# GLA stage: the per-level decayed query product moves from the vector engine to GpSimd, beside the key product

A Trainium2 kernel in raw Bass, reviewed for correctness before it was run.

## The reference

~~~python
import math
import jax
import jax.numpy as jnp
from jax import lax
import numpy as np
D_MODEL = 1024
BATCH = 1
SEQ = 1024
DEPTH = 1
PLE_DIM = 256
D_MIX = D_MODEL
GLA_WIDTH = D_MIX // 2
GDN_WIDTH = D_MIX - GLA_WIDTH
GLA_HEADS = 4
GLA_DV = GLA_WIDTH // GLA_HEADS
GLA_DK = GLA_DV // 2
GLA_GATE_RANK = 16
GLA_GATE_NORM = 16.0
GDN_HEADS = 4
GDN_DK = GDN_WIDTH // GDN_HEADS
GDN_DV = GDN_WIDTH // GDN_HEADS
GDN_QKV = 2 * GDN_HEADS * GDN_DK + GDN_HEADS * GDN_DV
CONV_WIDTH = 4
CHUNK = 64
N_EXPERTS = 32
TOP_K = 4
D_FF = D_MODEL
SWIGLU_LIMIT = 7.0
SWIGLU_ALPHA = 1.702
MOE_BLOCK = 128
EPS = 1e-6
IN_SPLITS = (GLA_HEADS * GLA_DK, GLA_HEADS * GLA_DK, GLA_WIDTH, GLA_WIDTH, GLA_GATE_RANK,
             GDN_QKV, GDN_WIDTH, GDN_HEADS, GDN_HEADS)
D_IN = 2 * GLA_HEADS * GLA_DK + 2 * GLA_WIDTH + GLA_GATE_RANK + GDN_QKV + GDN_WIDTH + 2 * GDN_HEADS
kernel_name = 'hybrid_gla_gdn_moe_ple_block'
def rmsnorm(x, g):
    xf = x.astype(jnp.float32)
    y = xf * lax.rsqrt(jnp.mean(xf * xf, axis=-1, keepdims=True) + EPS)
    return (y * g.astype(jnp.float32)).astype(x.dtype)
def l2norm(t):
    return t * lax.rsqrt(jnp.sum(t * t, axis=-1, keepdims=True) + EPS)
def to_chunks(t):
    B, S, H, d = t.shape
    return t.reshape(B, S // CHUNK, CHUNK, H, d).transpose(0, 3, 1, 2, 4).astype(jnp.float32)
def to_chunks_scalar(t):
    B, S, H = t.shape
    return t.reshape(B, S // CHUNK, CHUNK, H).transpose(0, 3, 1, 2).astype(jnp.float32)
def from_chunks(o):
    B, H, N, C, d = o.shape
    return o.transpose(0, 2, 3, 1, 4).reshape(B, N * C, H, d)
def causal_dwconv(x, w):
    K, Ch = w.shape
    return lax.conv_general_dilated(x, w[:, None, :].astype(x.dtype), window_strides=(1,),
                                    padding=[(K - 1, 0)], dimension_numbers=('NWC', 'WIO', 'NWC'),
                                    feature_group_count=Ch)
def gla_chunked(q, k, v, log_a):
    C = q.shape[-2]
    causal = jnp.tril(jnp.ones((C, C), bool))[:, :, None]
    def step(S, inp):
        q_c, k_c, v_c, a_c = inp
        b = jnp.cumsum(a_c, axis=-2)
        diff = b[..., :, None, :] - b[..., None, :, :]
        dec = jnp.exp(jnp.where(causal, diff, -jnp.inf))
        attn = jnp.einsum('bhid,bhjd,bhijd->bhij', q_c, k_c, dec)
        o = (jnp.einsum('bhid,bhde->bhie', q_c * jnp.exp(b), S)
             + jnp.einsum('bhij,bhje->bhie', attn, v_c))
        b_last = b[..., -1:, :]
        S = (jnp.exp(b_last)[..., 0, :, None] * S
             + jnp.einsum('bhjd,bhje->bhde', k_c * jnp.exp(b_last - b), v_c))
        return S, o
    B, H = q.shape[:2]
    S0 = jnp.zeros((B, H, q.shape[-1], v.shape[-1]), jnp.float32)
    xs = tuple(jnp.moveaxis(t, 2, 0) for t in (q, k, v, log_a))
    _, o = lax.scan(step, S0, xs)
    return jnp.moveaxis(o, 0, 2)
def gated_delta_chunked(q, k, v, g, beta):
    C = q.shape[-2]
    dv = v.shape[-1]
    strict = jnp.tril(jnp.ones((C, C), bool), -1)
    causal = jnp.tril(jnp.ones((C, C), bool))
    b = jnp.cumsum(g, axis=-1)
    diff = b[..., :, None] - b[..., None, :]
    kk = jnp.einsum('bhnid,bhnjd->bhnij', k, k)
    L = jnp.where(strict, beta[..., :, None] * jnp.exp(jnp.where(strict, diff, 0.0)) * kk, 0.0)
    eye = jnp.eye(C, dtype=jnp.float32)
    rhs = jnp.concatenate([beta[..., None] * v, (beta * jnp.exp(b))[..., None] * k], axis=-1)
    sol = lax.linalg.triangular_solve(eye + L, rhs, left_side=True, lower=True, unit_diagonal=True)
    u, w = sol[..., :dv], sol[..., dv:]
    qk = jnp.einsum('bhnid,bhnjd->bhnij', q, k)
    a_qk = jnp.where(causal, jnp.exp(jnp.where(causal, diff, 0.0)) * qk, 0.0)
    q_dec = q * jnp.exp(b)[..., None]
    k_dec = k * jnp.exp(b[..., -1:] - b)[..., None]
    chunk_dec = jnp.exp(b[..., -1])
    def step(S, inp):
        u_c, w_c, q_c, k_c, a_c, d_c = inp
        delta = u_c - jnp.einsum('bhcd,bhde->bhce', w_c, S)
        o = jnp.einsum('bhcd,bhde->bhce', q_c, S) + jnp.einsum('bhij,bhje->bhie', a_c, delta)
        S = d_c[..., None, None] * S + jnp.einsum('bhcd,bhce->bhde', k_c, delta)
        return S, o
    B, H = q.shape[:2]
    S0 = jnp.zeros((B, H, q.shape[-1], dv), jnp.float32)
    xs = tuple(jnp.moveaxis(t, 2, 0) for t in (u, w, q_dec, k_dec, a_qk, chunk_dec))
    _, o = lax.scan(step, S0, xs)
    return jnp.moveaxis(o, 0, 2)
def moe_ffn(xn, w_router, b_router, w_gate_up, b_gate_up, w_down, b_down):
    B, S, D = xn.shape
    T = B * S
    A = T * TOP_K
    xt = xn.reshape(T, D)
    logits = (xt @ w_router + b_router).astype(jnp.float32)
    top_logit, top_e = lax.top_k(logits, TOP_K)
    gates = jax.nn.softmax(top_logit, axis=-1)
    flat_e = top_e.reshape(A).astype(jnp.int32)
    order = jnp.argsort(flat_e)
    e_sorted = flat_e[order]
    tok_sorted = order // TOP_K
    gate_sorted = gates.reshape(A)[order]
    counts = jnp.zeros((N_EXPERTS,), jnp.int32).at[flat_e].add(1)
    padded = (counts + MOE_BLOCK - 1) // MOE_BLOCK * MOE_BLOCK
    start = jnp.cumsum(counts) - counts
    pad_end = jnp.cumsum(padded)
    pad_start = pad_end - padded
    dest = pad_start[e_sorted] + jnp.arange(A, dtype=jnp.int32) - start[e_sorted]
    n_blocks = -(-A // MOE_BLOCK) + N_EXPERTS
    x_pad = jnp.zeros((n_blocks * MOE_BLOCK, D), xn.dtype).at[dest].set(xt[tok_sorted])
    block_e = jnp.minimum(jnp.searchsorted(pad_end, jnp.arange(n_blocks, dtype=jnp.int32) * MOE_BLOCK,
                                           side='right'), N_EXPERTS - 1)
    def expert_block(args):
        xb, e = args
        hgu = xb @ w_gate_up[e] + b_gate_up[e]
        gate, up = jnp.split(hgu, 2, axis=-1)
        gate = jnp.minimum(gate, SWIGLU_LIMIT)
        up = jnp.clip(up, -SWIGLU_LIMIT, SWIGLU_LIMIT)
        act = (up + 1.0) * gate * jax.nn.sigmoid(SWIGLU_ALPHA * gate)
        return act @ w_down[e] + b_down[e]
    y_pad = lax.map(expert_block, (x_pad.reshape(n_blocks, MOE_BLOCK, D), block_e))
    y_sorted = y_pad.reshape(n_blocks * MOE_BLOCK, D)[dest]
    y = jnp.zeros((T, D), y_sorted.dtype).at[tok_sorted].add(
        y_sorted * gate_sorted[:, None].astype(y_sorted.dtype))
    return y.reshape(B, S, D)
def setup_inputs(seed: int = 0) -> dict:
    key = jax.random.key(seed)
    ks = jax.random.split(key, 24)
    f32 = jnp.float32
    def nrm(k, shape, scale):
        return jax.random.normal(k, shape, f32) * scale
    def gain(k, shape):
        return 1.0 + 0.02 * jax.random.normal(k, shape, f32)
    dt = jnp.exp(jax.random.uniform(ks[9], (DEPTH, GDN_HEADS), f32, math.log(1e-3), math.log(1e-1)))
    return {
        'x': nrm(ks[0], (BATCH, SEQ, D_MODEL), 1.0),
        'p': nrm(ks[1], (DEPTH, BATCH, SEQ, PLE_DIM), 1.0),
        'g_mix': gain(ks[2], (DEPTH, D_MODEL)),
        'w_in': nrm(ks[3], (DEPTH, D_MODEL, D_IN), D_MODEL ** -0.5),
        'w_gla_gate': nrm(ks[4], (DEPTH, GLA_GATE_RANK, GLA_HEADS * GLA_DK), GLA_GATE_RANK ** -0.5),
        'b_gla_gate': nrm(ks[5], (DEPTH, GLA_HEADS * GLA_DK), 0.1),
        'g_gla_out': gain(ks[6], (DEPTH, GLA_DV)),
        'w_conv': nrm(ks[7], (DEPTH, CONV_WIDTH, GDN_QKV), CONV_WIDTH ** -0.5),
        'gdn_a_log': jnp.log(jax.random.uniform(ks[8], (DEPTH, GDN_HEADS), f32, 1.0, 16.0)),
        'gdn_dt_bias': dt + jnp.log(-jnp.expm1(-dt)),
        'g_gdn_out': gain(ks[10], (DEPTH, GDN_DV)),
        'w_out': nrm(ks[11], (DEPTH, D_MIX, D_MODEL), D_MIX ** -0.5),
        'g_moe': gain(ks[12], (DEPTH, D_MODEL)),
        'w_router': nrm(ks[13], (DEPTH, D_MODEL, N_EXPERTS), D_MODEL ** -0.5),
        'b_router': nrm(ks[14], (DEPTH, N_EXPERTS), 0.01),
        'w_gate_up': nrm(ks[15], (DEPTH, N_EXPERTS, D_MODEL, 2 * D_FF), D_MODEL ** -0.5),
        'b_gate_up': nrm(ks[16], (DEPTH, N_EXPERTS, 2 * D_FF), 0.01),
        'w_down': nrm(ks[17], (DEPTH, N_EXPERTS, D_FF, D_MODEL), D_FF ** -0.5),
        'b_down': nrm(ks[18], (DEPTH, N_EXPERTS, D_MODEL), 0.01),
        'g_ple_in': gain(ks[19], (DEPTH, D_MODEL)),
        'w_ple_gate': nrm(ks[20], (DEPTH, D_MODEL, D_MODEL), D_MODEL ** -0.5),
        'w_ple_proj': nrm(ks[21], (DEPTH, PLE_DIM, D_MODEL), PLE_DIM ** -0.5),
        'g_ple_post': gain(ks[22], (DEPTH, D_MODEL)),
        'g_final': gain(ks[23], (D_MODEL,)),
    }
def reference(x, p, g_mix, w_in, w_gla_gate, b_gla_gate, g_gla_out, w_conv, gdn_a_log, gdn_dt_bias,
              g_gdn_out, w_out, g_moe, w_router, b_router, w_gate_up, b_gate_up, w_down, b_down,
              g_ple_in, w_ple_gate, w_ple_proj, g_ple_post, g_final):
    B, S, D = x.shape
    split_idx = np.cumsum(IN_SPLITS)[:-1].tolist()
    h = x
    for i in range(DEPTH):
        n = rmsnorm(h, g_mix[i])
        proj = n @ w_in[i]
        gq, gk, gv, gr, glr, dqkv, dz, da, db = jnp.split(proj, split_idx, axis=-1)
        log_a = jax.nn.log_sigmoid((glr @ w_gla_gate[i] + b_gla_gate[i]).astype(jnp.float32)) / GLA_GATE_NORM
        o_gla = gla_chunked(
            to_chunks(gq.reshape(B, S, GLA_HEADS, GLA_DK).astype(jnp.float32) * GLA_DK ** -0.5),
            to_chunks(gk.reshape(B, S, GLA_HEADS, GLA_DK)),
            to_chunks(gv.reshape(B, S, GLA_HEADS, GLA_DV)),
            to_chunks(log_a.reshape(B, S, GLA_HEADS, GLA_DK)))
        o_gla = rmsnorm(from_chunks(o_gla), g_gla_out[i]).reshape(B, S, GLA_WIDTH) * jax.nn.silu(gr)
        qkv = jax.nn.silu(causal_dwconv(dqkv, w_conv[i]))
        dq = qkv[..., :GDN_HEADS * GDN_DK].reshape(B, S, GDN_HEADS, GDN_DK).astype(jnp.float32)
        dk = qkv[..., GDN_HEADS * GDN_DK:2 * GDN_HEADS * GDN_DK].reshape(B, S, GDN_HEADS, GDN_DK).astype(jnp.float32)
        dv = qkv[..., 2 * GDN_HEADS * GDN_DK:].reshape(B, S, GDN_HEADS, GDN_DV)
        dq = l2norm(dq) * GDN_DK ** -0.5
        dk = l2norm(dk)
        g_dec = -jnp.exp(gdn_a_log[i].astype(jnp.float32)) * jax.nn.softplus(
            (da + gdn_dt_bias[i]).astype(jnp.float32))
        beta = jax.nn.sigmoid(db.astype(jnp.float32))
        o_gdn = gated_delta_chunked(to_chunks(dq), to_chunks(dk), to_chunks(dv),
                                    to_chunks_scalar(g_dec), to_chunks_scalar(beta))
        o_gdn = rmsnorm(from_chunks(o_gdn), g_gdn_out[i]).reshape(B, S, GDN_WIDTH) * jax.nn.silu(dz)
        mixed = jnp.concatenate([o_gla, o_gdn], axis=-1).astype(h.dtype)
        h = h + mixed @ w_out[i]
        h = h + moe_ffn(rmsnorm(h, g_moe[i]), w_router[i], b_router[i], w_gate_up[i], b_gate_up[i],
                        w_down[i], b_down[i])
        pe = rmsnorm(p[i] @ w_ple_proj[i], g_ple_post[i])
        gate = jax.nn.sigmoid(rmsnorm(h, g_ple_in[i]) @ w_ple_gate[i])
        h = h + gate * pe
    return rmsnorm(h, g_final)
_drawn_inputs = setup_inputs
def setup_inputs(seed=0):
    import zlib
    import numpy as np
    out = dict(_drawn_inputs(seed))
    spreads = {}
    factors = {'b_gate_up': 8.0,
     'b_down': 8.0,
     'g_ple_in': 21.683,
     'g_ple_post': 21.101,
     'g_final': 8.476}
    for name, (base, spread) in spreads.items():
        noise = np.random.default_rng([zlib.crc32(name.encode()), seed]).standard_normal(out[name].shape)
        drawn = base * np.exp(spread * noise) if base else spread * noise
        out[name] = jnp.asarray(drawn.astype(out[name].dtype))
    for name, factor in factors.items():
        out[name] = (out[name] * factor).astype(out[name].dtype)
    return out
~~~

## The kernel before

This version passed the check below.

Parts that the change does not touch are left out, as marked.

~~~python
from contextlib import ExitStack, contextmanager
import numpy as np
import concourse.bass as bass
from concourse import mybir
F32 = mybir.dt.float32
F32R = mybir.dt.float32r
BF16 = mybir.dt.bfloat16
I32 = mybir.dt.int32
U32 = mybir.dt.uint32
ALU = mybir.AluOpType
ACT = mybir.ActivationFunctionType
AX = mybir.AxisListType
P = 128
T, D = 1024, 1024
NT, KT = T // P, D // P
C = 64
NC = T // C
NH = 4
GK = 64
PLE = 256
E, TOPK, FF = 32, 4, 1024
EPS = 1e-6
HALF = 512
C_GQK, C_GV, C_GR, C_GLR, C_QKV, C_DZ, C_DAB = 0, 512, 1024, 1536, 1552, 3088, 3600
NQKV = 12
TAPS = 4
CAP = 192
ROUNDS = -(-T // CAP)
Y_FIRST, Y_ROUND = (E + 1) * CAP, E * CAP
PASSES = ((192, 2), (182, 1), (174, 1), (168, 1), (158, 1), (152, 2), (146, 3), (142, 2), (134, 6), (128, 3), (124, 2),
          (120, 2), (116, 2), (112, 2), (108, 2))
NARROW = sum(ranks for columns, ranks in PASSES if columns > P)
SQ = 32
QUARTERS = P // SQ
PIECE = D // QUARTERS
BLOCKS, BLOCKS_NARROW = CAP // SQ, P // SQ
LEVELS = 6
K_ID, K_TRI, K_CHUNK, K_HALF, K_STRICT, K_ONES, K_LEVEL = 0, 128, 256, 384, 640, 768, 896
K_IOTA = K_LEVEL + LEVELS * P
K_TOK = K_IOTA + CAP
K_E = K_TOK + 2 * NT
K_SPARE = K_E + E
K_BLOCK = K_SPARE + E
K_QUARTER = K_BLOCK + P // 32
K_FOLD = K_QUARTER + 1
K_END = K_FOLD + P
R_MIX, R_PLE, R_BG, R_GLA, R_GDN, R_CONV = 0, 8, 16, 18, 19, 20
R_END = R_CONV + TAPS * NQKV
# ... lines 49 to 74 left out
def stage_signals(nc, stage):
    sems = []
    def sem(name):
        sems.append(nc.alloc_semaphore(name=f"{stage}_{name}"))
# ... lines 79 to 82 left out
IN_PIECES = [("gqk", 0), ("gqk", 1), ("small", 0)] + [("qkv", j) for j in range(NQKV)]
IN_PIECES += [(kind, j) for kind in ("gv", "gr", "dz") for j in range(NH)] + [("gqk", 2), ("gqk", 3)]
Y, GN, BETA, BN, EBN, KDS, BKE, SP, AB = range(9)
# ... lines 86 to 88 left out
def project(nc, g, sem):
    KINDS = IN_PIECES
    EARLY = 3
    UNITS = [(i, h) for h in range(2) for i in range(EARLY)] + [(i, h) for i in range(EARLY, len(KINDS)) for h in range(2)]
    BANKS, RING_W = 4, 3
    SMALL, FIRST_QKV, FIRST_BACK = KINDS.index(("small", 0)), KINDS.index(("qkv", 0)), KINDS.index(("gv", 0))
    last_unit = {i: UNITS.index((i, 1)) for i in range(len(KINDS))}
    BACK = [u for u, (i, _) in enumerate(UNITS) if KINDS[i][0] in ("gv", "gr", "dz")]
    with ExitStack() as ph:
        def sb(name, shape, dt=F32):
            return ph.enter_context(nc.sbuf_tensor(name, shape, dt))
# ... lines 100 to 107 left out
        ps = ph.enter_context(nc.psum_tensor("project_psum", [P, 8, HALF], F32))
# ... lines 109 to 143 left out
        def _(sp):
# ... lines 145 to 169 left out
            for t in range(4, NT):
                x_tile(t)
                if t == 4:
                    piece(2)
            for i in range(3, len(KINDS)):
                piece(i)
        @block.gpsimd
        def _(pool):
            pool.memset(g.gqkT[:, 0, 0:P + HALF], 0.0).then_inc(blank, 1)
            pool.wait_ge(run_sum, 2)
            for n, (level, p) in enumerate(LEVEL_STEPS):
                at = g.qkvT[:, NQKV - 2 + n % 2, :]
                if n >= 2:
                    pool.wait_ge(dist_out[n % 2], 16 * (n // 2))
                first, second = block_halves(at, level)
                b_first, b_second = block_halves(g.b[:, p, :], level)
                middle = block_middle(g.b[:, p, :], level)
                pool.tensor_tensor(first, middle, b_first, ALU.subtract).then_inc(dist_made, 1)
                pool.tensor_tensor(second, b_second, middle, ALU.subtract).then_inc(dist_made, 1)
                pool.wait_ge(dist_made, 2 * n + 2)
                pool.dma_start(g.dist_dram[n], at).then_inc(dist_out[n % 2], 16)
            for s in dist_out:
                pool.wait_ge(s, 16 * len(LEVEL_STEPS) // 2).then_inc(dist_all, 1)
            for n, u in enumerate(BACK):
                i, h = UNITS[u]
# ... lines 195 to 204 left out
            for s in rows_out:
                pool.wait_ge(s, 16 * len(BACK) // 2)
        @block.tensor
        def _(pe):
# ... lines 209 to 268 left out
            pe.wait_ge(blank, 1)
            keep_running(pe, ps[:, 2, :], g.gqkT[:, 0, :], 7)
            pe.wait_ge(ident_in, 16)
            for t in range(4):
                turn_tile(t)
                if t >= 1:
                    keep_running(pe, ps[:, 2, :], g.gqkT[:, 0, :], 1)
            pe.wait_ge(par_in, 16 * 6)
            pe.transpose(ps[:, 5, 0:R_END], par_rows[:], g.k[0:R_END, K_ID:K_ID + R_END]).then_inc(par_turned, 1)
# ... lines 278 to 281 left out
            turn_tile(NT - 1)
            for u in range(EARLY, len(UNITS)):
                unit(u)
                if u == last_unit[SMALL] + 1:
# ... lines 286 to 295 left out
        def _(act):
# ... lines 297 to 381 left out
            for u, (i, h) in enumerate(UNITS):
# ... lines 383 to 386 left out
                if kind == "gqk":
                    act.activation(g.gqkT[:, j, cols], src, ACT.Copy,
                                   scale=GK ** -0.5 if j < 2 else 1.0).then_inc(emptied, 1)
                elif kind == "small":
# ... lines 391 to 409 left out
                else:
# ... lines 411 to 415 left out
                    act.copy(across[:, n % 2], src).then_inc(emptied, 1)
                if u == last_unit[i] and i + RING_W < len(KINDS):
                    split(i + RING_W)
                n = u - BACK[0]
                if 0 <= n <= len(BACK):
                    if n == 0:
                        conv_sigmoid(NQKV - 1)
# ... lines 423 to 432 left out
        def _(dve):
# ... lines 434 to 500 left out
            HEAD_STEPS = {4: head_y_of, 6: head_decay, 9: head_keep, 11: head_beta}
# ... lines 502 to 513 left out
                        dve.wait_ge(tap_done, TAPS * j + tap)
                        dve.scalar_tensor_tensor(out=acc[j % 2], in0=seen, scalar=col, in1=acc[j % 2],
                                                 op0=ALU.mult, op1=ALU.add).then_inc(tap_done, 1)
                split(FIRST_QKV + 3 + j)
                if j == 0:
                    gate_running_sums()
                dve.wait_ge(sig_done, j + 1)
                if j == NQKV - 2:
                    dve.wait_ge(dist_all, 2)
                dve.tensor_tensor(g.qkvT[:, j, :], acc[j % 2], sg, ALU.mult).then_inc(silu_done, 1)
                if j in HEAD_STEPS:
                    HEAD_STEPS[j]()
            def l2_scale(j):
                dve.wait_ge(l2_root, 2 * (j + 1))
                dve.reciprocal(rt[j % 2], rt[j % 2]).then_inc(l2_inv, 1)
                dve.wait_ge(l2_inv, j + 1)
                dve.scalar_tensor_tensor(out=g.qkvT[:, j, :], in0=g.qkvT[:, j, :], scalar=P ** -0.5 if j < NH else 1.0,
                                         in1=rt[j % 2], op0=ALU.mult, op1=ALU.mult).then_inc(l2_done, 1)
            def gate_product(m):
                n = 2 * NH + m
                dve.wait_ge(gate_sig, m + 1)
                dve.wait_ge(rows_out[n % 2], 16 * (n // 2))
                dve.tensor_tensor(rows[n % 2], ps[:, 6 + n % 2, :], gsig[n % 2], ALU.mult).then_inc(gate_kept, 1)
            ahead = FIRST_BACK + 3
            for j in range(6):
                l2_scale(j)
                if j % 2 == 1:
                    split(ahead + j // 2)
            for m in range(4 * NH):
                if m % 2 == 0 and ahead + 3 + m // 2 < len(KINDS):
                    split(ahead + 3 + m // 2)
                if m < 2:
                    l2_scale(6 + m)
                gate_product(m)
def w_in_pieces(w_in):
    first = {"gqk": C_GQK, "qkv": C_QKV, "gv": C_GV, "gr": C_GR, "dz": C_DZ}
    small = np.zeros((D, P), np.float32)
    small[:, 0:16], small[:, 32:40] = w_in[0, :, C_GLR:C_GLR + 16], w_in[0, :, C_DAB:C_DAB + 8]
    cols = [small if kind == "small" else w_in[0, :, first[kind] + j * P:first[kind] + (j + 1) * P] for kind, j in IN_PIECES]
    return np.ascontiguousarray(np.concatenate(cols, axis=1).reshape(KT, P, -1, P).transpose(2, 1, 0, 3).reshape(-1, P, D))
LEVEL_STEPS = [(l, p) for l in range(LEVELS) for p in range(2)]
def block_halves(ap, level):
    m = 1 << level
    v = ap.rearrange("p (a i) -> p a i", i=2 * m)
    return v[:, :, 0:m], v[:, :, m:2 * m]
def block_middle(ap, level):
    m = 1 << level
    return ap.rearrange("p (a i) -> p a i", i=2 * m)[:, :, m - 1:m].to_broadcast([P, T // (2 * m), m])
def gla(nc, g, sem):
    STEPS = [("diag", p) for p in range(2)] + LEVEL_STEPS
    DISTS = 4
    with ExitStack() as ph:
        def sb(name, shape, dt=F32):
            return ph.enter_context(nc.sbuf_tensor(name, shape, dt))
        b = g.b
        A = sb("gla_scores", [P, NH, NT, C])
        cut = sb("gla_level_masks", [P, 1 + LEVELS, C])
        dist = sb("gla_dist", [P, DISTS, T])
        Q = sb("gla_q_level", [P, 2, T])
        K = sb("gla_k_level", [P, 2, T])
        qe = sb("gla_q_decayed", [P, NH, T])
        kdn = sb("gla_k_decayed", [P, NT, 2 * P])
        S = sb("gla_states", [P, 2, NC, P])
        dec = sb("gla_chunk_decay", [P, 2, NC])
        stat = sb("gla_stat", [P, 2, NT, NH])
        gate = sb("gla_gate_in", [P, 2, HALF])
        on = sb("gla_out_normed", [P, 2, HALF])
        ps = ph.enter_context(nc.psum_tensor("gla_psum", [P, 8, HALF], F32))
        gv_in, gate_in = sem("gv_in"), [sem(f"gate_in{i}") for i in range(2)]
        zeroed, decay_done, q_done, k_done = sem("zeroed"), sem("level_decay"), sem("q_level"), sem("k_level")
        rest_zeroed, blanked = sem("rest_zeroed"), sem("level_rows_zeroed")
        masks_done, dist_in = sem("level_masks"), [sem(f"distances_in{i}") for i in range(DISTS)]
        score_done, kept = sem("scores"), sem("scores_kept")
        edge_exp, chunk_exp, qe_done, last_dist, kd_done = sem("edge_exp"), sem("chunk_exp"), sem("q_decayed"), sem("last_dist"), sem("k_decayed")
        k_turned, k_natural, added, state_done = sem("k_turned"), sem("k_natural"), sem("state_added"), sem("state_done")
        out_done, squares, roots, inverses, normed, o_turned, o_kept = (sem(n) for n in ("out", "out_squares", "out_roots", "out_inverse", "out_normed", "out_turned", "out_kept"))
        ident = g.k[:, K_ID:K_ID + P]
        block = ph.enter_context(nc.Block())
        def bank_of(step, parity):
            return 2 * (step % 4) + parity
        @block.sync
        def _(sp):
            for n in range(2, len(STEPS)):
                if n >= 2 + DISTS:
                    sp.wait_ge(q_done, n - 1 - DISTS)
                    sp.wait_ge(k_done, n - 1 - DISTS)
                sp.dma_start(dist[:, n % DISTS, :], g.dist_dram[n - 2]).then_inc(dist_in[n % DISTS], 16)
                if n == 1 + DISTS:
                    sp.dma_start(g.gv[:], g.gv_dram.rearrange("(t p) d -> p t d", p=P)).then_inc(gv_in, 16)
            for t in range(NT):
                if t >= 2:
                    sp.wait_ge(normed, NH * (t - 1))
                sp.dma_start(gate[:, t % 2, :], g.gates_dram[0].rearrange("(t p) d -> t p d", p=P)[t]).then_inc(gate_in[t % 2], 16)
        @block.gpsimd
        def _(pool):
            pool.memset(A[:], 0.0).then_inc(zeroed, 1)
            for n in range(2, len(STEPS)):
                level, p = STEPS[n]
                pool.wait_ge(decay_done, n - 1)
                if n >= 4:
                    pool.wait_ge(score_done, 2 * (n - 1))
                else:
                    pool.wait_ge(blanked, 2 * (n - 1))
                pool.tensor_tensor(block_halves(K[:, n % 2, :], level)[0], block_halves(g.gqkT[:, 2 + p, :], level)[0],
                                   block_halves(dist[:, n % DISTS, :], level)[0], ALU.mult).then_inc(k_done, 1)
            pool.memset(qe[:], 0.0).then_inc(rest_zeroed, 1)
            pool.memset(S[:, :, 0, :], 0.0).then_inc(rest_zeroed, 1)
        @block.tensor
        def _(pe):
            for n, (level, p) in enumerate(STEPS):
                if n >= 2:
                    pe.wait_ge(q_done, n - 1)
                    pe.wait_ge(k_done, n - 1)
                if n >= 4:
                    pe.wait_ge(kept, 2 * (n - 3))
                for parity in range(2):
                    rows = slice(GK * parity, GK * (parity + 1))
                    for c in range(NC):
                        t, r = c // 2, c % 2
                        cols = slice(c * C, (c + 1) * C)
                        kk, qq = (g.gqkT[rows, 2 + p, cols], g.gqkT[rows, p, cols]) if level == "diag" else (K[rows, n % 2, cols], Q[rows, n % 2, cols])
                        mm = pe.matmul(ps[C * r:C * (r + 1), bank_of(n, parity), t * C:(t + 1) * C], kk, qq, start=True, stop=True)
                    mm.then_inc(score_done, 1)
                if n == 1:
                    keep_running(pe, ps[:, 7, :], g.k, 7)
            pe.wait_ge(kept, 22)
            keep_running(pe, ps[:, 4, :], g.k, 3)
            for q in range(4):
                p, half = q // 2, q % 2
                pe.wait_ge(kd_done, p + 1)
                pe.wait_ge(kept, 2 * len(STEPS) - 2 * (1 - p))
                for i in range(4):
                    t = 4 * half + i
                    mm = pe.transpose(ps[:, q, i * P:(i + 1) * P], K[:, p, t * P:(t + 1) * P], ident)
                mm.then_inc(k_turned, 1)
            keep_running(pe, ps[:, 4, :], g.k, 2)
            def update(c):
                t, r = c // 2, c % 2
                rows = slice(C * r, C * (r + 1))
                if c == 0:
                    pe.wait_ge(k_natural, 4)
                    pe.wait_ge(gv_in, 16)
                if c >= 4:
                    pe.wait_ge(state_done, 2 * (c - 3))
                for h in range(NH):
                    p, e = h // 2, h % 2
                    mm = pe.matmul(ps[GK * e:GK * (e + 1), c % 4, p * P:(p + 1) * P], kdn[rows, t, p * P + GK * e:p * P + GK * (e + 1)],
                                   g.gv[rows, t, h * P:(h + 1) * P], start=True, stop=True)
                mm.then_inc(added, 1)
            def output(t):
                if t >= 1:
                    pe.wait_ge(state_done, 2 * min(2 * t + 1, NC - 1))
                else:
                    pe.wait_ge(state_done, 2)
                    pe.wait_ge(qe_done, 4)
                if t >= 2:
                    pe.wait_ge(normed, NH * (t - 1))
                bank = 4 + t % 2
                for h in range(NH):
                    for r in range(2):
                        rows = slice(C * r, C * (r + 1))
                        pe.matmul(ps[rows, bank, h * P:(h + 1) * P], A[rows, h, t, :], g.gv[rows, t, h * P:(h + 1) * P],
                                  start=(h == 0), stop=False, skip_group_check=True)
                    for r in range(2):
                        mm = pe.matmul(ps[C * r:C * (r + 1), bank, h * P:(h + 1) * P], qe[:, h, t * P + C * r:t * P + C * (r + 1)],
                                       S[:, h // 2, 2 * t + r, :], start=False, stop=(h == NH - 1), skip_group_check=True)
                mm.then_inc(out_done, 1)
            def turn_out(t):
                pe.wait_ge(normed, NH * (t + 1))
                if t >= 2:
                    pe.wait_ge(o_kept, t - 1)
                for h in range(NH):
                    mm = pe.transpose(ps[:, 6 + t % 2, h * P:(h + 1) * P], on[:, t % 2, h * P:(h + 1) * P], ident)
                mm.then_inc(o_turned, 1)
            for c in range(4):
                update(c)
            for t in range(NT):
                output(t)
                for c in (2 * t + 4, 2 * t + 5):
                    if c < NC - 1:
                        update(c)
                if t >= 1:
                    turn_out(t - 1)
            turn_out(NT - 1)
        @block.scalar
        def _(act):
            for r in range(2):
                rows, cols = slice(C * r, C * (r + 1)), slice(C * r, C * (r + 1))
                act.copy(cut[rows, 0, :], g.k[rows, K_ID:K_ID + P][:, cols]).then_inc(masks_done, 1)
                act.copy(cut[rows, 1:, :], g.k[rows, K_LEVEL:K_LEVEL + LEVELS * P].rearrange("p (l c) -> p l c", c=P)[:, :, cols]).then_inc(masks_done, 1)
            for n in range(2, len(STEPS)):
                act.wait_ge(dist_in[n % DISTS], 16 * ((n - 2) // DISTS + 1))
                act.activation(dist[:, n % DISTS, :], dist[:, n % DISTS, :], ACT.Exp, scale=1.0 / 16).then_inc(decay_done, 1)
                if n < 4:
                    for what in (Q, K):
                        act.activation(what[:, n % 2, :], g.k[:, 0:T], ACT.Copy, scale=0.0).then_inc(blanked, 1)
            act.activation(dec[:], b[:].rearrange("p a (c i) -> p a c i", i=C)[:, :, :, C - 1], ACT.Exp, scale=1.0 / 16).then_inc(chunk_exp, 1)
            for p in range(2):
                act.wait_ge(last_dist, p + 1)
                act.activation(Q[:, p, :], Q[:, p, :], ACT.Exp, scale=1.0 / 16).then_inc(chunk_exp, 1)
            act.wait_ge(q_done, len(STEPS) - 2)
            act.wait_ge(k_done, len(STEPS) - 2)
            for p in range(2):
                act.activation(dist[:, p, :], b[:, p, :], ACT.Exp, scale=1.0 / 16).then_inc(chunk_exp, 1)
            for q in range(4):
                p, half = q // 2, q % 2
                act.wait_ge(k_turned, q + 1)
                act.copy(kdn[:, 4 * half:4 * half + 4, p * P:(p + 1) * P], ps[:, q, :].rearrange("p (t c) -> p t c", t=4)).then_inc(k_natural, 1)
            for t in range(NT):
                act.wait_ge(out_done, t + 1)
                for h in range(NH):
                    act.activation(dist[:, 0, h * P:(h + 1) * P], ps[:, 4 + t % 2, h * P:(h + 1) * P], ACT.Square,
                                   accum_out=stat[:, 0, t, h:h + 1]).then_inc(squares, 1)
                act.wait_ge(squares, NH * (t + 1))
                act.activation(stat[:, 1, t, :], stat[:, 0, t, :], ACT.Sqrt, scale=1.0 / P, bias=g.eps[:, 0:1]).then_inc(roots, 1)
                if t >= 1:
                    act.wait_ge(o_turned, t)
                    act.activation(g.mixA[:, :, (t - 1) * P:t * P], ps[:, 6 + (t - 1) % 2, :].rearrange("p (h c) -> p h c", h=NH),
                                   ACT.Copy, scale=g.par[:, R_GLA:R_GLA + 1]).then_inc(o_kept, 1)
            act.wait_ge(o_turned, NT)
            act.activation(g.mixA[:, :, (NT - 1) * P:T], ps[:, 6 + (NT - 1) % 2, :].rearrange("p (h c) -> p h c", h=NH),
                           ACT.Copy, scale=g.par[:, R_GLA:R_GLA + 1]).then_inc(o_kept, 1)
        @block.vector
        def _(dve):
            def q_level(n):
                level, p = STEPS[n]
                dve.wait_ge(decay_done, n - 1)
                if n >= 4:
                    dve.wait_ge(score_done, 2 * (n - 1))
                else:
                    dve.wait_ge(blanked, 2 * (n - 2) + 1)
                dve.tensor_tensor(block_halves(Q[:, n % 2, :], level)[1], block_halves(g.gqkT[:, p, :], level)[1],
                                  block_halves(dist[:, n % DISTS, :], level)[1], ALU.mult).then_inc(q_done, 1)
            def keep(n):
                level, p = STEPS[n]
                mask = cut[:, 0 if level == "diag" else 1 + level, :]
                dve.wait_ge(score_done, 2 * n + 2)
                dve.copy_predicated(A[:, 2 * p:2 * p + 2].rearrange("p a t c -> p (a t) c"), mask.bitcast(I32).unsqueeze(1).to_broadcast([P, 2 * NT, C]),
                                    ps[:, bank_of(n, 0):bank_of(n, 1) + 1, :].rearrange("p a (t c) -> p (a t) c", t=NT)).then_inc(kept, 2)
            dve.wait_ge(masks_done, 4)
            dve.wait_ge(zeroed, 1)
            def last_distance(p):
                v = b[:, p, :].rearrange("p (a i) -> p a i", i=C)
                dve.wait_ge(score_done, 2 * len(STEPS) - 2 * (1 - p))
                dve.tensor_tensor(Q[:, p, :].rearrange("p (a i) -> p a i", i=C), v[:, :, C - 1:C].to_broadcast([P, NC, C]), v,
                                  ALU.subtract).then_inc(last_dist, 1)
            for n in range(len(STEPS)):
                keep(n)
                if n + 2 < len(STEPS):
                    q_level(n + 2)
                if n + 2 >= len(STEPS):
                    last_distance(n + 2 - len(STEPS))
            for p in range(2):
                dve.wait_ge(chunk_exp, 2 + p)
                dve.tensor_tensor(K[:, p, :], g.gqkT[:, 2 + p, :], Q[:, p, :], ALU.mult).then_inc(kd_done, 1)
            for p in range(2):
                dve.wait_ge(chunk_exp, 4 + p)
                dve.wait_ge(rest_zeroed, 2)
                for e in range(2):
                    rows = slice(GK * e, GK * (e + 1))
                    dve.tensor_tensor(qe[rows, 2 * p + e, :], g.gqkT[rows, p, :], dist[rows, p, :], ALU.mult).then_inc(qe_done, 1)
            def state(c):
                dve.wait_ge(added, c + 1)
                if c >= 1:
                    dve.wait_ge(state_done, 2 * c)
                for p in range(2):
                    dve.scalar_tensor_tensor(out=S[:, p, c + 1, :], in0=S[:, p, c, :], scalar=dec[:, p, c:c + 1],
                                             in1=ps[:, c % 4, p * P:(p + 1) * P], op0=ALU.mult, op1=ALU.add).then_inc(state_done, 1)
            def norm(t):
                dve.wait_ge(roots, t + 1)
                dve.reciprocal(stat[:, 1, t, :], stat[:, 1, t, :]).then_inc(inverses, 1)
                dve.wait_ge(inverses, t + 1)
                dve.wait_ge(gate_in[t % 2], 16 * (t // 2 + 1))
                if t >= 2:
                    dve.wait_ge(o_turned, t - 1)
                for h in range(NH):
                    cols = slice(h * P, (h + 1) * P)
                    dve.scalar_tensor_tensor(out=on[:, t % 2, cols], in0=ps[:, 4 + t % 2, cols], scalar=stat[:, 1, t, h:h + 1],
                                             in1=gate[:, t % 2, cols], op0=ALU.mult, op1=ALU.mult).then_inc(normed, 1)
            for c in range(4):
                state(c)
            for t in range(NT):
                norm(t)
                for c in (2 * t + 4, 2 * t + 5):
                    if c < NC - 1:
                        state(c)
def delta(nc, g, sem):
    with ExitStack() as ph:
        def sb(name, shape, dt=F32):
            return ph.enter_context(nc.sbuf_tensor("dn_" + name, shape, dt))
        G, H = NH * P, NH * C
        E_ = sb("pair_decay", [P, NT, G])
        LT = sb("lower_T", [P, NT, H])
        inv_T = sb("inv_T", [P, NT, H])
        inv = sb("inv", [P, NT, H])
        u = sb("u", [P, NT, G])
        cuts = sb("level_masks", [P, 1 + LEVELS, C])
        aqk = sb("scores_T", [P, NT, G])
        bk = sb("beta_k", [P, NT, G])
        tmp = sb("tmp", [P, 6, G])
        small, decS = g.small, g.decS
        S = sb("state", [P, 2, G])
        stat = sb("stat", [P, 2, NT, NH])
        first_root = sb("first_root", [P, 1])
        ps = ph.enter_context(nc.psum_tensor("dn_psum", [P, 8, HALF], F32))
        wT = E_
        half_rows = [slice(C * r, C * (r + 1)) for r in range(2)]
        ident, tri = g.k[:, K_ID:K_ID + P], g.k[:, K_TRI:K_TRI + P]
        def heads(ap):
            return ap.rearrange("p (h c) -> p h c", h=NH)
        def narrow(ap):
            return ap.rearrange("p (h c) -> p h c", h=NH)
        def mask(l):
            return cuts[:, l, :].unsqueeze(1).to_broadcast([P, NH, C])
        def w_bank(t):
            return 0 if t % 2 else 4
        def over(ap):
            return ap.unsqueeze(2).to_broadcast([P, NH, P])
        gate_in = [sem(f"gate_in{i}") for i in range(2)]
        scaled, rows_done, kq_done, kv_turned = sem("scaled_triangles"), sem("rows"), sem("kk_qk"), sem("kv_turned")
        row_exp, apart, pair_exp, prod, masked, qd_done, nat_done, v_done = (sem(n) for n in (
            "row_exp", "apart", "pair_exp", "products", "scores_masked", "q_decayed", "k_natural", "v_natural"))
        masks_done = sem("level_masks_ready")
        cut0, inv0, inv_turned = sem("first_cut"), sem("inv_T_first"), sem("inv_turned")
        cut, x_done, x_kept, z_done, z_used = (sem(n) for n in ("cut", "x_done", "x_kept", "z_done", "z_used"))
        sol_done, w_kept, u_kept = sem("sol_done"), sem("w_kept"), sem("u_kept")
        s_zero, ws_done, delta_done, upd_done, s_decayed, s_done = (sem(n) for n in (
            "state_zero", "ws_done", "delta", "update", "state_decayed", "state"))
        out_done, squares, roots, inverses, normed, o_turned, o_kept = (sem(n) for n in (
            "out", "out_squares", "out_roots", "out_inverse", "out_normed", "out_turned", "out_kept"))
        ROWS, QK, KN, VN = 0, 3, 4, 5
        BROW, KK = [7, 1], [6, 2]
        STEPS = [(l, t) for l in range(1, LEVELS) for t in range(NT)]
        NORM_GATE, NORM_ON = [4, 5], [2, 3]
        PAIRS = 2
        pair_heads = [range(2 * i, 2 * i + 2) for i in range(PAIRS)]
        pair_cols = [slice(2 * i * P, (2 * i + 2) * P) for i in range(PAIRS)]
        block = ph.enter_context(nc.Block())
        @block.sync
        def _(sp):
            sp.wait_ge(w_kept, 2 * NT)
            for t in range(NT):
                if t >= 2:
                    sp.wait_ge(normed, NH * (t - 1))
                for rows, other in (half_rows, half_rows[::-1]):
                    sp.dma_start(tmp[rows, NORM_GATE[t % 2], :], g.gates_dram[1].rearrange("(t p) d -> t p d", p=P)[t][other]).then_inc(gate_in[t % 2], 16)
        @block.gpsimd
        def _(pool):
            pool.memset(S[:, 0, :], 0.0).then_inc(s_zero, 1)
            pool.wait_ge(s_zero, 1)
            for r, rows in enumerate(half_rows):
                if r == 1:
                    pool.wait_ge(masks_done, 2)
# ... lines 867 to 870 left out
            for t in range(NT):
# ... lines 872 to 878 left out
                pool.tensor_tensor(narrow(inv_T[:, t, :]), mask(LEVELS), narrow(tmp[:, 5, 0:H]), ALU.subtract).then_inc(inv0, 1)
            for s, (l, t) in enumerate(STEPS):
                if s == 0:
                    pool.wait_ge(cut0, NT)
# ... lines 883 to 894 left out
        def _(pe):
# ... lines 896 to 928 left out
            N = len(STEPS)
            for s in range(N + 1):
                if s < N:
                    l, t = STEPS[s]
                    if s == 0:
                        pe.wait_ge(prod, 4 * NT)
# ... lines 935 to 939 left out
                if 1 <= s <= N:
                    q = s - 1
                    l, t = STEPS[q]
                    pe.wait_ge(x_kept, q + 1)
                    if q >= 2:
# ... lines 945 to 1013 left out
        def _(act):
# ... lines 1015 to 1020 left out
            for t in range(NT):
# ... lines 1022 to 1032 left out
                for h in range(NH):
                    act.activation(g.qkvT[:, 2 * NH + h, t * P:(t + 1) * P], ps[:, VN, h * P:(h + 1) * P], ACT.Copy,
                                   scale=small[:, BETA, t, h:h + 1]).then_inc(v_done, 1)
            for s in range(len(STEPS)):
                act.wait_ge(x_done, s + 1)
                if s >= 2:
# ... lines 1039 to 1061 left out
        def _(dve):
# ... lines 1063 to 1096 left out
            turn_first(NT - 1)
            for s, (l, t) in enumerate(STEPS):
                dve.wait_ge(z_done, s + 1)
                if s >= NT:
                    dve.wait_ge(inv_turned, s - NT + 1)
                dve.tensor_tensor(inv_T[:, t, :], inv_T[:, t, :], ps[:, 2 + s % 2, 0:H], ALU.subtract).then_inc(z_used, 1)
                if s >= 1 and STEPS[s - 1][0] < LEVELS - 1:
                    dve.wait_ge(z_used, s)
                    turn(STEPS[s - 1][1])
            for t in range(NT):
                dve.wait_ge(sol_done, 2 * t + 2)
# ... lines 1108 to 1143 left out
def route(nc, g, sem):
    with ExitStack() as ph:
        def sb(name, shape, dt=F32):
            return ph.enter_context(nc.sbuf_tensor("rt_" + name, shape, dt))
# ... lines 1148 to 1168 left out
        ps = ph.enter_context(nc.psum_tensor("rt_psum", [P, 8, HALF], F32))
# ... lines 1170 to 1211 left out
        def _(pe):
# ... lines 1213 to 1245 left out
            def router_sum(t):
                pe.wait_ge(parts_kept, t + 1)
                if t == 0:
                    pe.wait_ge(b_kept, 2)
                    pe.wait_ge(stacked, len(groups))
                else:
                    pe.wait_ge(logit_sb, t)
# ... lines 1253 to 1367 left out
RING_A = 7
# ... lines 1369 to 1379 left out
class Experts:
    GATE_UP = [(0, 1), (2, 3)]
    DOWN = [(4, 0), (4, CAP), (5, 0), (5, CAP), (6, 0), (6, CAP), (7, P), (7, P + CAP)]
    SPARE, LIST = 6, 7
    def __init__(self, nc, g, sem, ph):
        self.nc, self.g = nc, g
        def sb(name, shape, dt=F32):
            return ph.enter_context(nc.sbuf_tensor("ex_" + name, shape, dt))
# ... lines 1388 to 1412 left out
        self.ps = ph.enter_context(nc.psum_tensor("ex_psum", [P, 8, HALF], F32))
# ... lines 1414 to 1822 left out
def finish(nc, g, sem):
    with ExitStack() as ph:
        def sb(name, shape, dt=F32):
            return ph.enter_context(nc.sbuf_tensor("fi_" + name, shape, dt))
# ... lines 1827 to 1838 left out
        ps = ph.enter_context(nc.psum_tensor("fi_psum", [P, 8, HALF], F32))
# ... lines 1840 to 2099 left out
_INS = ["x", "p", "g_mix", "w_in", "w_gla_gate", "b_gla_gate", "g_gla_out", "w_conv", "gdn_a_log", "gdn_dt_bias", "g_gdn_out",
# ... lines 2101 to 2104 left out
def program(nc, arrays, out):
# ... lines 2106 to 2116 left out
    g.gates_dram = nc.dram_tensor("gates_dram", (2, T, HALF), F32).ap()
    g.dist_dram = nc.dram_tensor("distances_dram", (len(LEVEL_STEPS), P, T), F32).ap()
    g.gv_dram = nc.dram_tensor("gv_dram", (T, HALF), F32).ap()
    g.xn_dram = nc.dram_tensor("xn_dram", (T, D), F32).ap()
    g.y_dram = nc.dram_tensor("y_dram", (Y_FIRST + (ROUNDS - 1) * Y_ROUND, D), F32).ap()
    with ExitStack() as ctx:
        def sb(name, shape, dt=F32):
            return ctx.enter_context(nc.sbuf_tensor(name, shape, dt))
# ... lines 2125 to 2127 left out
        g.setup_done = ctx.enter_context(nc.semaphore("setup_done"))
        g.ple_in = ctx.enter_context(nc.semaphore("embedding_weights_in"))
        g.w_in_ring = [ctx.enter_context(nc.semaphore(f"expert_weights_in{i}")) for i in range(12)]
        with ExitStack() as mixed:
            with ExitStack() as mixers:
                g.dab = mixers.enter_context(nc.sbuf_tensor("dab", [P, NT, 8], F32))
                g.small = mixers.enter_context(nc.sbuf_tensor("head_small", [P, 9, NT, NH], F32))
                g.decS = mixers.enter_context(nc.sbuf_tensor("head_chunk_decay", [P, 2, NT, NH], F32))
                g.heads = mixers.enter_context(nc.sbuf_tensor("head_parameters", [P, 2, NH], F32))
                g.qkvT = mixers.enter_context(nc.sbuf_tensor("qkvT", [P, NQKV, T], F32))
                with ExitStack() as gl:
                    g.gqkT = gl.enter_context(nc.sbuf_tensor("gqkT", [P, 4, T], F32))
                    g.b = gl.enter_context(nc.sbuf_tensor("gla_b", [P, 2, T], F32))
                    with stage_signals(nc, "project") as sem:
                        project(nc, g, sem)
                    g.gv = gl.enter_context(nc.sbuf_tensor("gv", [P, NT, HALF], F32))
                    g.mixA = mixed.enter_context(nc.sbuf_tensor("mixed_gla", [P, NH, T], F32, side="right"))
                    with stage_signals(nc, "gla") as sem:
                        gla(nc, g, sem)
                g.mixB = mixed.enter_context(nc.sbuf_tensor("mixed_delta", [P, NH, T], F32, side="right"))
# ... lines 2148 to 2163 left out
            g.hot = routed.enter_context(nc.sbuf_tensor("hot", [P, NT, TOPK, E], F32))
            g.ring_b = routed.enter_context(nc.sbuf_tensor("weight_ring_b", [P, 12 - RING_A, 2 * D], F32))
# ... lines 2166 to 2172 left out
def kernel(**inputs):
# ... lines 2174 to 2183 left out
    for name, a in given.items():
        arrays[f"in_{name}"] = a
        aps[name] = nc.dram_tensor(f"in_{name}", a.shape, _mybir.dt.from_np(a.dtype), kind="ExternalInput").ap()
    out = nc.dram_tensor("out", (1, T, D), F32, kind="ExternalOutput").ap()
# ... lines 2188 to 2191 left out
~~~

## The change

The change takes the per-level query scaling out of the vector engine's score loop and issues it on GpSimd, just before the matching key scaling, which already runs there. Both products need the same decay tile and the same release of the two-slot `Q` and `K` buffers, so one set of waits can serve both. The vector engine is left with only the masked score copies and the final distances, which should shorten its part of the level loop. The arithmetic and the semaphore counts are meant to stay as they were.

~~~diff
--- before.py
+++ after.py
@@ -613,8 +613,10 @@
                 if n >= 4:
                     pool.wait_ge(score_done, 2 * (n - 1))
                 else:
                     pool.wait_ge(blanked, 2 * (n - 1))
+                pool.tensor_tensor(block_halves(Q[:, n % 2, :], level)[1], block_halves(g.gqkT[:, p, :], level)[1],
+                                   block_halves(dist[:, n % DISTS, :], level)[1], ALU.mult).then_inc(q_done, 1)
                 pool.tensor_tensor(block_halves(K[:, n % 2, :], level)[0], block_halves(g.gqkT[:, 2 + p, :], level)[0],
                                    block_halves(dist[:, n % DISTS, :], level)[0], ALU.mult).then_inc(k_done, 1)
             pool.memset(qe[:], 0.0).then_inc(rest_zeroed, 1)
             pool.memset(S[:, :, 0, :], 0.0).then_inc(rest_zeroed, 1)
@@ -734,17 +736,8 @@
             act.activation(g.mixA[:, :, (NT - 1) * P:T], ps[:, 6 + (NT - 1) % 2, :].rearrange("p (h c) -> p h c", h=NH),
                            ACT.Copy, scale=g.par[:, R_GLA:R_GLA + 1]).then_inc(o_kept, 1)
         @block.vector
         def _(dve):
-            def q_level(n):
-                level, p = STEPS[n]
-                dve.wait_ge(decay_done, n - 1)
-                if n >= 4:
-                    dve.wait_ge(score_done, 2 * (n - 1))
-                else:
-                    dve.wait_ge(blanked, 2 * (n - 2) + 1)
-                dve.tensor_tensor(block_halves(Q[:, n % 2, :], level)[1], block_halves(g.gqkT[:, p, :], level)[1],
-                                  block_halves(dist[:, n % DISTS, :], level)[1], ALU.mult).then_inc(q_done, 1)
             def keep(n):
                 level, p = STEPS[n]
                 mask = cut[:, 0 if level == "diag" else 1 + level, :]
                 dve.wait_ge(score_done, 2 * n + 2)
@@ -758,10 +751,8 @@
                 dve.tensor_tensor(Q[:, p, :].rearrange("p (a i) -> p a i", i=C), v[:, :, C - 1:C].to_broadcast([P, NC, C]), v,
                                   ALU.subtract).then_inc(last_dist, 1)
             for n in range(len(STEPS)):
                 keep(n)
-                if n + 2 < len(STEPS):
-                    q_level(n + 2)
                 if n + 2 >= len(STEPS):
                     last_distance(n + 2 - len(STEPS))
             for p in range(2):
                 dve.wait_ge(chunk_exp, 2 + p)
~~~

## The check

The check is the build for the chip, then a run in the instruction-level simulator with its race detector on. The run must end, and the outputs must be finite and agree with the reference within bounds. The ways it can end:

A. it passes
B. a data race: two accesses to the same memory (SBUF, PSUM or DRAM) that nothing orders, a PSUM bank conflict among them
C. a semaphore race: a wait that different increments can meet, or an increment or clear that is not ordered with a wait and can change what the wait sees
D. deadlock or hang: instructions wait on each other for ever, whether the build finds the cycle, the simulator stops, or the run times out
E. NaN or inf turns up in an output or on the way
F. wrong values: finite, but they differ from the reference by more than the check allows
G. a read of memory that was never written or still holds another tile's data, or an access out of bounds
H. the build refuses the kernel: no space, an operand or instruction that the hardware rules do not allow, or a check of the builder such as low-precision accumulation
I. the chip stops the program with an error

## The review, before the run

`STEPS` has 14 entries: two diagonal steps and twelve level steps. Steps n and n-2 always share the same pair p.

**Q buffer, writes.** GpSimd now writes `Q[:, n % 2]`.
- For n = 2 and 3 it waits `blanked` at 2 and 4. ACT blanks Q and then K in each step, so both clears are done.
- For n >= 4 it waits `score_done` at 2(n-1), which is the end of step n-2's matmuls, the last readers of that slot. Safe.

**Q buffer, later writers.** `last_distance(p)` on the vector engine overwrites Q after `score_done` 26 or 28. PE reached those counts only after waiting `q_done` 11 or 12. The GpSimd write is therefore ordered through PE. Safe.

**dist.** Both GpSimd products follow `decay_done` n-1. SP reloads a slot after `q_done` and `k_done` reach n-5; at n = 6 that is 1, step 2's product. ACT's final reuse waits for 12 of each, and the loop still makes exactly 12 of each. Safe.

**Semaphores.** `q_done` still has one incrementing engine. Its pattern matches `k_done`, which the earlier version already ran from GpSimd.

**Deadlock.** PE step n needs GpSimd step n and `kept` 2(n-3). GpSimd step n needs only PE step n-2 and ACT. The vector engine needs PE step n. There is no cycle.

**PSUM.** Step n reuses the banks of step n-4, and `pe.wait_ge(kept, 2 * (n - 3))` covers that directly. `keep_running` on bank 4 follows `kept` 22, which covers step 10. Safe.

**Build and numerics.** All three operands are SBUF fp32, with the same kind of view as the K product. `level`, `p` and `DISTS` are in scope in the GpSimd block. The product is the same fp32 multiply.

**A, the score buffer.** This place deserves the least trust. `keep(n)` issues `dve.copy_predicated(A[:, 2 * p:2 * p + 2]...)`. Both `keep(n-2)` and `keep(n)` name the same half of A as a partly written output. There is no vector-engine wait on `kept`.

Before the change, the order came indirectly:
- The vector engine ran `keep(n-2)` and then `q_level(n)`, which raised `q_done`.
- PE step n waited for that `q_done`.
- `keep(n)` waited for PE step n through `score_done` 2n+2.

So the completion of `keep(n-2)` preceded `keep(n)` along a semaphore path.

Now `q_done` comes from GpSimd and carries nothing about the vector engine. For n = 2, `keep(2)` waits `score_done` 6. PE step 2 waits `q_done` 1 and `k_done` 1. GpSimd waits `decay_done` 1 and `blanked` 2. None of these passes through `keep(0)`. For n = 6, the only vector-engine fact reaching `keep(6)` is `kept` 6, which covers `keep(0)` to `keep(2)`, while the overlapping write is `keep(4)`. Every n from 2 to 13 has such a pair, with only program order between the two writes.

Whether program order is enough depends on the race detector. The Trainium skill's VectorE page says back-to-back vector instructions do not make a read-after-write safe, and that one intervening op removes the stale read. `keep(n-1)` does intervene. The masks also appear to select disjoint entries, so values should survive.

The kernel elsewhere guards same-engine overlaps with explicit waits, such as `tap_done`, `state_done`, `inverses` and `z_used`. In `delta` the vector engine waits `inv_turned` before rewriting `inv_T`, although `turn` is called from that same engine's block. That suggests same-engine overlaps are expected to carry a semaphore. A predicated copy also keeps old contents of its output, so it may count as a read too. No line here closes the gap; a `dve.wait_ge(kept, 2 * (n - 1))` before the copy for n >= 2 would.

Chances: A 0.40, B 0.53, C 0.02, D 0.01, E 0.01, F 0.01, G 0.01, H 0.01, I 0.00.

Forecast: B

## The result

The version failed with a data race.

~~~text
RaceCondition: Single-core race (core 0)
WRITE(gla_scores) without proper synchronization with prior op WRITE(gla_scores) which is DVE instruction #172, but this WRITE is only synchronized with DVE instructions through #171.
Prior Instruction I-4014 : DVE CopyPredicated out=[dt.float32@gla_scores_set:[[2048, 128], [1, 1024]]] in=[dt.int32@gla_level_masks_set:[[448, 128], [0, 16], [1, 64]], dt.float32@gla_psum_set:[[4096, 128], [1, 1024]]]  update:S[gla_scores_kept]+=2
Current Instruction I-4018 : DVE CopyPredicated out=[dt.float32@gla_scores_set:[[2048, 128], [1, 1024]]] in=[dt.int32@gla_level_masks_set+64:[[448, 128], [0, 16], [1, 64]], dt.float32@gla_psum_set+2048:[[4096, 128], [1, 1024]]]  update:S[gla_scores_kept]+=2
~~~

## The repair

A later version passed the same check. Against the failing version:

~~~diff
--- before.py
+++ after.py
@@ -735,18 +735,20 @@
             act.wait_ge(o_turned, NT)
             act.activation(g.mixA[:, :, (NT - 1) * P:T], ps[:, 6 + (NT - 1) % 2, :].rearrange("p (h c) -> p h c", h=NH),
                            ACT.Copy, scale=g.par[:, R_GLA:R_GLA + 1]).then_inc(o_kept, 1)
         @block.vector
         def _(dve):
             def keep(n):
                 level, p = STEPS[n]
                 mask = cut[:, 0 if level == "diag" else 1 + level, :]
                 dve.wait_ge(score_done, 2 * n + 2)
+                if n >= 2:
+                    dve.wait_ge(kept, 2 * (n - 1))
                 dve.copy_predicated(A[:, 2 * p:2 * p + 2].rearrange("p a t c -> p (a t) c"), mask.bitcast(I32).unsqueeze(1).to_broadcast([P, 2 * NT, C]),
                                     ps[:, bank_of(n, 0):bank_of(n, 1) + 1, :].rearrange("p a (t c) -> p (a t) c", t=NT)).then_inc(kept, 2)
             dve.wait_ge(masks_done, 4)
             dve.wait_ge(zeroed, 1)
             def last_distance(p):
                 v = b[:, p, :].rearrange("p (a i) -> p a i", i=C)
                 dve.wait_ge(score_done, 2 * len(STEPS) - 2 * (1 - p))
                 dve.tensor_tensor(Q[:, p, :].rearrange("p (a i) -> p a i", i=C), v[:, :, C - 1:C].to_broadcast([P, NC, C]), v,
                                   ALU.subtract).then_inc(last_dist, 1)
~~~

## Why

The two instructions in the message can be counted out from their operands.

- The prior one reads the masks at offset 0 and PSUM at offset 0. That is `cut[:, 0]`, the diagonal mask, and banks 0 and 1. `bank_of(0, 0)` is 0, so this is `keep(0)`.
- The current one reads the masks at +64, which is `cut[:, 1]`, level 0. It reads PSUM at +2048, and 2048 / 512 is bank 4, which is `bank_of(2, 0)`. This is `keep(2)`.
- Both write `gla_scores` from offset 0 over 1024 elements, which is `A[:, 0:2]`: 2 × `NT` × `C` = 2 × 8 × 64. Steps 0 and 2 both have p = 0.

So the race is between the first two masked copies into the same half of `A`. `keep(1)` lies between them but writes the other half.

**How they were ordered before.** The vector engine ran `keep(0)` and then `q_level(2)`, whose multiply raised `q_done` to 1. PE step 2 has `pe.wait_ge(q_done, n - 1)`, so it waited for that value. Its matmuls raised `score_done` to 6, and `keep(2)` starts with `dve.wait_ge(score_done, 2 * n + 2)`, which is 6. The chain ran from the vector engine through PE and back, and it carried the completion of `keep(0)`. No line stated this order as a purpose; it was a side effect of where the Q product ran.

**How the change broke it.** The Q product and its `.then_inc(q_done, 1)` moved to GpSimd. For n = 2 GpSimd waits `decay_done` 1 and `blanked` 2, both raised by ACT. PE step 2 waits only `q_done` and `k_done`, since its `kept` wait begins at n = 4. Nothing that reaches `keep(2)` now contains `keep(0)`. The message says this: the prior write is DVE instruction #172 and the current one is synchronized only through #171, the one before it.

For later steps the PSUM wait `pe.wait_ge(kept, 2 * (n - 3))` covers `keep(0)` to `keep(n-4)`. The overlapping write is `keep(n-2)`, so by the code every n from 2 to 13 has the same gap. The message shows only n = 2; the others were not run to a report of their own.

**The repair.** Two lines in `keep` remove the fault: `if n >= 2:` and `dve.wait_ge(kept, 2 * (n - 1))`. Each `keep` adds 2, so after `keep(0)` to `keep(n-2)` the count is 2(n-1). For n = 2 the wait is for 2, which is `keep(0)`; for n = 13 it is for 24, which covers `keep(11)`. The waited increments come from earlier instructions of the same in-order queue, so the wait cannot block for ever. The Q product stays on GpSimd and this version passed, so for this check the lost order was all that had to be replaced. The repair contains no other lines.

This is a real order, not only a quieted check: the second copy is held until the semaphore of the first has fired. The evidence does not settle whether the unordered version would ever have produced a wrong value. The mask contents are built in lines not printed. If the masks select disjoint entries, and a predicated copy writes only selected entries, the two copies never change the same element. The message gives each copy's output as the whole 1024-element range and lists the mask as a plain input.

## On a chip

Probably little or no harm, though nothing was run on a chip. The Trainium skill's VectorE page reports that consecutive vector operations without a semaphore can give stale reads, and that one intervening operation removes them; `keep(1)` intervenes here, but those measurements are for reads after writes, not for two overlapping predicated copies. The masks also look disjoint from their names and use, which no shown line proves.

## The review in hindsight

The forecast was right, and so was the cause. The deciding step was to ask what else the moved increment had carried: "So the completion of `keep(n-2)` preceded `keep(n)` along a semaphore path", followed by "Now `q_done` comes from GpSimd and carries nothing about the vector engine." The worked case n = 2 is the pair the tool reported, and the wait it proposed, `dve.wait_ge(kept, 2 * (n - 1))`, is the one in the repair.

One supporting argument was weaker than it looked. Of the guards it cites, `tap_done`, `state_done` and `inverses` protect a read of a value just written, whereas the reported pair is a write against a write. `turn`, which it uses for `inv_turned` and which follows the `z_used` wait, is defined in lines left out. These examples could not show how the detector treats two writes on one engine. The review had left that open ("Whether program order is enough depends on the race detector") and kept 0.40 on a pass.

## What to carry to other kernels

When an instruction that raises a semaphore moves to another engine, equal counts are not enough. List everything the old engine had done before that increment, and check which later waits relied on it, including waits that return to the same engine through a third one. This race detector did not take program order on one engine as order between two overlapping writes, and its message gave the output of each predicated copy as the whole range. Where a buffer is written repeatedly by one engine, a wait on the semaphore that the earlier write itself raises states the order directly, without leaning on where another instruction runs.
